# A change to a kernel

A Trainium2 kernel in Tile. Each change is traced through the code before it is run; then its result is given, and at the end why.

## The inputs

From the reference program:

~~~python
D_MODEL = 1024
BATCH = 1
SEQ = 512
DEPTH = 1
HEAD_DIM = 64
MOBA_HEADS = D_MODEL // 128
MOBA_WIDTH = MOBA_HEADS * HEAD_DIM
DIFF_HEADS = D_MODEL // 256
DIFF_QK_WIDTH = DIFF_HEADS * 2 * HEAD_DIM
DIFF_VDIM = 2 * HEAD_DIM
DIFF_WIDTH = DIFF_HEADS * DIFF_VDIM
MIX_WIDTH = MOBA_WIDTH + DIFF_WIDTH
IN_WIDTH = 4 * MOBA_WIDTH + 2 * DIFF_QK_WIDTH + 2 * DIFF_WIDTH
MOBA_BLOCK = 256
MOBA_TOPK = 3
MOBA_QCHUNK = 32
DIFF_QBLOCK = 128
NORM_EPS = 1e-6
NEG_INF = -1e30
D_MIX = D_MODEL
ATTN_HEADS = (D_MIX // 2) // HEAD_DIM
ATTN_DIM = ATTN_HEADS * HEAD_DIM
CONV_DIM = D_MIX - ATTN_DIM
CONV_K = 3
IDX_HEADS = 8
IDX_DIM = 64
IDX_SCALE = (IDX_DIM ** -0.5) * (IDX_HEADS ** -0.5)
TOPK_KEYS_MAX = 256
QUERY_BLOCK = 128
ROPE_THETA = 500000.0
ROPE_DIM = HEAD_DIM // 4
N_EXPERTS = 64
TOP_K_EXPERTS = 8
EXPERT_DIM = 256
SHARED_DIM = 256
ROUTED_SCALE = 2.5
DISPATCH_BLOCK = 128
EPS = 1e-6
IN_COLS = sum(IN_SPLITS)
_drawn_inputs = setup_inputs
def setup_inputs(seed=0):
    out = dict(first_inputs(seed))
    for name, value in second_inputs(seed + 1).items():
        if name != "x":
            out[name + "_2"] = value
    return out
def setup_inputs(seed=0):
    import zlib
    import numpy as np
    out = dict(_drawn_inputs(seed))
    spreads = {}
    factors = {'moba_q_norm': 5.265,
     'moba_k_norm': 5.834,
     'diff_q_norm': 3.587,
     'diff_k_norm': 3.969,
     'lambda_q2': 4.835,
     'lambda_k2': 6.013,
     'diff_subln': 3.134,
     'norm1_g_2': 2.971,
     'q_norm_g_2': 37.983,
     'k_norm_g_2': 42.063,
     'kidx_norm_g_2': 30.119,
     'lambda_q1': 4.805,
     'lambda_k1': 6.612,
     'norm2_g_2': 8.0,
     'router_bias_2': 8.0}
    for name, (base, spread) in spreads.items():
        noise = np.random.default_rng([zlib.crc32(name.encode()), seed]).standard_normal(out[name].shape)
        drawn = base * np.exp(spread * noise) if base else spread * noise
        out[name] = __import__('jax').numpy.asarray(drawn.astype(out[name].dtype))
    for name, factor in factors.items():
        out[name] = (out[name] * factor).astype(out[name].dtype)
    return out
~~~

## The kernel

This version passes the check below. Parts that the changes do not touch are left out, as marked.

~~~python
import math
from contextlib import ExitStack
import numpy as np
import concourse.bass as bass
import concourse.tile as tile
from concourse import mybir
F32 = mybir.dt.float32
F32R = mybir.dt.float32r
I32 = mybir.dt.int32
BF16 = mybir.dt.bfloat16
ET = mybir.EngineType
AF = mybir.ActivationFunctionType
# ... lines 13 to 22 left out
class K:
    def __init__(self, ctx, tc, A, out, taps=None):
# ... lines 25 to 27 left out
        self.RA, self.RB, self.TL, self.only2 = 3, 2, 4, False
        self.R = self.RA + self.RB
# ... lines 30 to 32 left out
    def rsqrt(self, y, a, n, name="rs"):
        V = self.nc.vector
        sh = self.small.tile([128, n], I32, name=name + "_i")
        t = self.small.tile([128, n], F32, name=name + "_t")
        V.tensor_scalar(sh, a.bitcast(I32), 1, None, op0=OP.logical_shift_right)
        V.tensor_scalar(y.bitcast(I32), sh, -1.0, float(0x5F3759DF), op0=OP.mult, op1=OP.add)
# ... lines 39 to 56 left out
    def proj_nat(self, xh, xl, pieces, ncol=512, acc=None, quarters=range(4), first=None):
        nc = self.nc
        acc = acc or [self.ps.tile([128, 512], F32, name="acc", bufs=4) for _ in range(NT)]
        for q in quarters:
            hi, lo = first if first and q == 0 else self.wsplit(pieces, ncol, q)
            self.pump(self.rate)
            for t in range(NT):
                ts = slice(t * 128, (t + 1) * 128)
# ... lines 65 to 70 left out
    def proj_T(self, xh, xl, pieces, ncol=512):
        nc = self.nc
        ne = -(-ncol // 128)
        acc = [self.ps.tile([128, 512], F32, name="acc", bufs=4) for _ in range(ne)]
        for q in range(4):
            hi, lo = self.wsplit(pieces, ncol, q)
            self.pump(self.rate)
            for e in range(ne):
                m = min(128, ncol - e * 128)
                es = slice(e * 128, e * 128 + m)
# ... lines 81 to 94 left out
    def scale_rows(self, dst, src, r):
        nc = self.nc
        for cs in (slice(0, 512), slice(512, D)):
# ... lines 98 to 118 left out
    def qk_norm(self, acc, parts, name, rope=None, row=None):
# ... lines 120 to 167 left out
    def stack(self, qn, nq, nk, first=0):
        nc, big = self.nc, self.big
        qs, ks, kl = [], [], []
        for j in range((nq + nk) // 2):
# ... lines 172 to 183 left out
            else:
                k = big.tile([128, 2, 512], F32R, name="kT", bufs=2)
                l = big.tile([64, 2, 512], F32R, name="kX", bufs=2)
                for h in range(2):
                    at, other = slice(h * 64, (h + 1) * 64), slice((1 - h) * 64, (2 - h) * 64)
# ... lines 189 to 194 left out
    def softmax_rows(self, i, qT, kT, kX, bias, P):
# ... lines 196 to 198 left out
        qs = slice(i * 128, (i + 1) * 128)
# ... lines 200 to 240 left out
    def consts(self):
        nc, ctx, tc, A = self.nc, self.ctx, self.tc, self.A
        c = self.c = ctx.enter_context(tc.tile_pool(name="consts", bufs=1))
        self.ps1 = ExitStack()
        self.ps = self.ps1.enter_context(tc.tile_pool(name="ps", bufs=1, space=PSUM, reuse_waits="tile"))
# ... lines 246 to 269 left out
    def block1(self):
# ... lines 271 to 282 left out
        for cs in (slice(0, 512), slice(512, D)):
# ... lines 284 to 291 left out
        self.bg, self.rate = [], 1
        moT = self.b1b.tile([128, 4, 512], F32, name="moT", bufs=1)
        don = self.b1b.tile([128, NT, 4, 128], F32, name="don", bufs=1)
        def tables():
# ... lines 296 to 318 left out
            self.bg = [self.ada_gen(j) for j in range(6)]
# ... lines 320 to 330 left out
        def moba_unit(u, V, acc=None):
            acc = acc or self.proj_nat(hh, hl, pq(0, u))
            qn = self.qk_norm(acc, [(slice(0, 4), gm, True), (slice(4, 8), None, True)], "m", row=(self.rx, self.rx2))
# ... lines 334 to 341 left out
        def diff_unit(u, V):
            acc = self.proj_nat(hh, hl, pq(4 * H, u))
            qn = self.qk_norm(acc, [(slice(0, 4), gd, True), (slice(4, 8), None, True)], "d", row=(self.rx, self.rx2))
# ... lines 345 to 368 left out
        acc = None
        with self.tc.manual_schedule(engines={ET.Activation}):
# ... lines 371 to 389 left out
        acc = self.proj_T(hh, hl, [(w, 7 * H, 512)])
# ... lines 391 to 394 left out
        acc = self.proj_T(hh, hl, [(w, 3 * H, 512)])
# ... lines 396 to 413 left out
    def block1_out(self):
# ... lines 415 to 429 left out
        for cb in range(2):
            acc = self.proj_nat(mh, ml, [(A["w_out"][0], cb * 512, 512)])
            for t in range(NT):
                v = self.x1[:, t, cb * 512:(cb + 1) * 512]
# ... lines 434 to 443 left out
    def ada_gen(self, j):
        nc, A = self.nc, self.A
        w = A["w_ada_2"][0]
        for hb in range(2):
# ... lines 448 to 451 left out
            for k in range(0, NK, 2):
# ... lines 453 to 457 left out
                yield
# ... lines 459 to 466 left out
        yield
    def pump(self, n=1):
        for _ in range(n):
            while self.bg:
                try:
                    next(self.bg[0])
                    break
                except StopIteration:
                    self.bg.pop(0)
# ... lines 476 to 501 left out
    def block2_in(self):
        nc, A = self.nc, self.A
        n1 = self.cols(A["norm1_g_2"][0], "n1")
        while len(self.ada) < 3:
            self.pump()
# ... lines 507 to 518 left out
    def block2(self):
# ... lines 520 to 528 left out
        acc = self.proj_T(hh, hl, [(w, KI, 72)], 72)
# ... lines 530 to 558 left out
        acc = self.proj_nat(hh, hl, [(w, QI, 512)])
        qn = self.qk_norm(acc, [(slice(0, 8), None, False)], "i", rope=True)
# ... lines 561 to 583 left out
        def topk():
# ... lines 585 to 588 left out
            yield
            for rd in range(16):
                for i in (1, 2, 3):
# ... lines 592 to 594 left out
                    yield
# ... lines 596 to 598 left out
            yield
        self.bg.insert(0, topk())
# ... lines 601 to 605 left out
        def unit_qk(u):
            acc = self.proj_nat(hh, hl, pq(u))
            qn = self.qk_norm(acc, [(slice(0, 4), gq, True), (slice(4, 8), gk, True)], "a", rope=True)
# ... lines 609 to 613 left out
        acc = self.proj_nat(hh, hl, [(w, V0, 512)])
# ... lines 615 to 631 left out
        while self.bg and len(self.ada) < 6:
            self.pump()
# ... lines 634 to 636 left out
        acc = self.proj_T(hh, hl, [(w, BG, 512)])
# ... lines 638 to 645 left out
        acc = self.proj_nat(mh, ml, [(A["w_out_2"][0], 0, 512)], quarters=range(2))
# ... lines 647 to 649 left out
    def block2_out(self):
        nc, A = self.nc, self.A
        mh, ml, acc = self.mix
        x2 = self.x2
        g1 = self.big.tile([128, D], F32, name="gate1")
        for cb in range(2):
            piece = [(A["w_out_2"][0], cb * 512, 512)]
            acc = self.proj_nat(mh, ml, piece) if cb else self.proj_nat(mh, ml, piece, acc=acc, quarters=range(2, 4))
            cs = slice(cb * 512, (cb + 1) * 512)
            if cb == 0:
# ... lines 660 to 664 left out
            for t in range(NT):
# ... lines 666 to 669 left out
                nc.scalar.activation(sq, x2[:, t, cs], AF.Square, accum_out=self.ssq[:, cb, t:t + 1])
# ... lines 671 to 763 left out
    def bank(self, name, i=0):
        return self.fixed(self.ps2, name, i, {"p1": 2, "y": 4}.get(name, 1), [128, 512])
    def xg(self, e):
        return self.fixed(self.px, "xg", e, self.LA + 1, [128, 16, 128])
    def w13(self, e):
        return self.fixed(self.rp if e % self.R < self.RA else self.rpb[e % self.R], "w13_", e, self.R, [128, 2, NK, 256])
    def w2t(self, e):
        return self.fixed(self.rp if e % self.R < self.RA else self.rpb[e % self.R] if e % self.R == self.RA else self.rpd, "w2t_", e, self.R, [128, 2, D])
    def load_static(self):
        nc, A = self.nc, self.A
        for e in range(self.RA):
            for j, name in enumerate(("w1_2", "w3_2")):
                nc.sync.dma_start(self.w13(e)[:, j], A[name][0, e].rearrange("(p k) f -> p k f", k=NK))
                yield
            nc.sync.dma_start(self.w2t(e), A["w2_2"][0, e].rearrange("(k p) d -> p k d", p=128))
            yield
# ... lines 780 to 788 left out
    def load_place(self, e, part):
        nc = self.nc
        c = nc.values_load(self.clsi[0:1, e:e + 1], engines=(ET.SP,), min_val=0, max_val=len(self.ARMS) - 1,
                           skip_runtime_bounds_check_because="a sum of comparisons")
        with self.tc.If(c > 0):
            ev = nc.values_load(self.ordi[0:1, e:e + 1], engines=(ET.SP,), min_val=0, max_val=63,
# ... lines 795 to 799 left out
    def pace(self, ap):
        if len(self.loads) >= self.THR:
            self.nc.values_load(self.loads[-self.THR].bitcast(I32), engines=(ET.SP,),
# ... lines 803 to 806 left out
    def h2_rows(self, big, keep):
# ... lines 808 to 810 left out
        wrh, wrl = self.wr
        ss = self.small.tile([128, NT], F32, name="ss")
        r = self.small.tile([128, NT], F32, name="r")
        nc.vector.tensor_tensor(ss, self.ssq[:, 0], self.ssq[:, 1], op=OP.add)
        nc.vector.tensor_scalar(ss, ss, 1.0 / D, EPS, op0=OP.mult, op1=OP.add)
        self.rsqrt(r, ss, NT)
        dg = big.tile([128, NT, 128], F32, name="dg")
        for t in range(NT):
            nc.vector.tensor_scalar(dg[:, t], self.ident, r[:, t:t + 1], None, op0=OP.mult)
        hh = keep.tile([128, NK, 512], F32R, name="hh2")
        hl = keep.tile([128, NK, 512], F32R, name="hl2")
        pl = self.bank("lp")
        banks = [("p1", 0), ("p1", 1), ("pt", 0), ("y", 0), ("y", 1), ("y", 2), ("y", 3)]
        for k in range(NK + 2):
            if k in self.XR:
                t, eng = self.XR[k]
                xn = big.tile([128, D], F32, name="xn", bufs=3)
                if eng:
                    nc.scalar.activation(xn, x2[:, t], AF.Copy, scale=r[:, t:t + 1])
                else:
                    nc.gpsimd.tensor_scalar(xn, x2[:, t], r[:, t:t + 1], None, op0=OP.mult)
                nc.sync.dma_start(self.h2d[t * 128:(t + 1) * 128], xn)
            if k < NK:
                p = self.bank(*banks[k % len(banks)])
                for t in range(NT):
                    nc.tensor.matmul(p[:, t * 128:(t + 1) * 128], x2[:, t].rearrange("p (i b) -> p b i", b=NK)[:, k],
                                     dg[:, t], start=True, stop=True)
                f = big.tile([128, 512], F32, name="hTf", bufs=2)
                n2k, s2k = self.n2c[:, k:k + 1], self.s2c[:, k:k + 1]
                nc.scalar.activation(hh[:, k], p, AF.Identity, scale=n2k, bias=s2k)
                if k in self.FD:
                    nc.vector.tensor_scalar(f, p, n2k, s2k, op0=OP.mult, op1=OP.add)
                else:
                    nc.scalar.activation(f, p, AF.Identity, scale=n2k, bias=s2k)
                nc.vector.tensor_tensor(hl[:, k], f, hh.bitcast(F32)[:, k], op=OP.subtract)
            if k >= 2:
                j = k - 2
                nc.tensor.matmul(pl[:64], wrh[:, j], hh[:, j], start=(j == 0), stop=False)
                nc.tensor.matmul(pl[:64], wrl[:, j], hh[:, j], start=False, stop=False)
                nc.tensor.matmul(pl[:64], wrh[:, j], hl[:, j], start=False, stop=(j == 7))
        lt = self.keep.tile([64, 512], F32, name="lt")
        nc.scalar.activation(lt, pl[:64], AF.Sigmoid)
        self.hT = hh, hl
        return lt
    def route(self, big, lt):
        nc, V = self.nc, self.nc.vector
        self.lab("router")
# ... lines 858 to 864 stand in the diff
        V.tensor_tensor(bs, p[:, :, :64], self.rb[:, None, :].to_broadcast([128, NT, 64]), op=OP.add)
        mr = big.tile([128, NT, 64], F32, name="rmr")
        mk = big.tile([128, NT, 64], BF16, name="rmk")
        m8 = big.tile([128, NT, 8], F32, name="rm8")
        for t in range(NT):
            V.max(m8[:, t], bs[:, t])
            V.match_replace(mr[:, t], m8[:, t], bs[:, t], -3e38)
        V.tensor_tensor(mk, mr, bs, op=OP.not_equal)
        RA = self.RA
        p3 = self.bank("p1", 1).rearrange("p (t e) -> p t e", t=NT)
        self.positions(p3[:, :, :RA], mk[:, :, :RA])
        self.lab("counts")
        pc = self.bank("p1", 0)
        for t in range(NT):
            nc.tensor.matmul(pc[:, :64], self.onesb, mk[:, t], start=(t == 0), stop=(t == NT - 1))
        for t in range(NT):
            nc.tensor.matmul(pc[:64, 64:65], mk[:, t], self.onesb[:, 0:1], start=(t == 0), stop=(t == NT - 1))
        pm = self.bank("pt")
        for t in range(NT):
# ... lines 884 to 890 stand in the diff
        V.tensor_reduce(gs, gt, AX.X, OP.add)
        V.scalar_tensor_tensor(self.posm[:, :, :RA], p3[:, :, :RA], 1.0, mk[:, :, :RA], op0=OP.add, op1=OP.mult)
        self.lists(0, "a", slice(0, 2))
        V.reciprocal(gs, gs)
        V.tensor_scalar(gs, gs, 2.5, None, op0=OP.mult)
# ... lines 896 to 902 stand in the diff
        pg = self.bank("pt")
        for t in range(NT):
# ... lines 905 to 914 stand in the diff
        nc, V, RA = self.nc, self.nc.vector, self.RA
        ccol = cnt[:64, 64:65]
        key = big.tile([64, 64], F32, name="key")
        V.scalar_tensor_tensor(key, cnt[:64, :64], 64.0, self.iota64[:64], op0=OP.mult, op1=OP.subtract)
        kc = big.tile([64, 1], F32, name="kc")
        V.scalar_tensor_tensor(kc, ccol, 64.0, self.tcol[:64], op0=OP.mult, op1=OP.subtract)
        gtm = big.tile([64, 64], F32, name="gtm")
        gtn = big.tile([64, 64], F32, name="gtn")
        r_, n_, m_, ih, ia, u_, pl_ = [big.tile([64, 1], F32, name=f"w{i}") for i in range(7)]
        V.tensor_scalar(gtm, key, kc, None, op0=OP.is_gt)
        V.tensor_scalar(gtn, cnt[:64, :64], 0.0, None, op0=OP.is_gt)
        V.tensor_reduce(r_, gtm[:, RA:], AX.X, OP.add)
        V.tensor_reduce(n_, gtn[:, RA:], AX.X, OP.add)
        V.tensor_scalar(m_, n_, float(self.TL), 0.0, op0=OP.subtract, op1=OP.max)
        V.scalar_tensor_tensor(ih, r_, 2.0, m_, op0=OP.mult, op1=OP.is_lt)
        V.tensor_tensor(ia, r_, m_, op=OP.is_lt)
        V.scalar_tensor_tensor(u_, r_, -1.5, m_, op0=OP.mult, op1=OP.add)
        V.tensor_tensor(ia, ia, ih, op=OP.subtract)
        V.tensor_scalar(u_, u_, 2.0, -1.0, op0=OP.mult, op1=OP.add)
        V.tensor_tensor(ih, ih, r_, op=OP.mult)
        V.tensor_tensor(u_, u_, ia, op=OP.mult)
        V.scalar_tensor_tensor(u_, r_, float(RA), u_, op0=OP.add, op1=OP.add)
        V.tensor_tensor(pl_, u_, ih, op=OP.add)
        V.tensor_copy(pl_[:RA], self.tcol[:RA])
        oh = big.tile([64, 64], F32, name="oh64")
# ... lines 940 to 955 stand in the diff
        V.tensor_copy(self.ordi, pc[0:1, 192:256])
        cs_ = big.tile([1, 64], F32, name="cslot")
        V.tensor_copy(cs_, pc[0:1, 256:320])
        V.tensor_copy(self.cnti, cs_)
        self.classes(big, self.clsi[:, RA:], cs_[:, RA:])
        mn = big.tile([1, 2], F32, name="cmax")
        V.tensor_reduce(mn[:, 0:1], cs_, AX.X, OP.max)
        V.tensor_scalar(mn[:, 1:2], n_[0:1], float(RA), None, op0=OP.add)
        V.tensor_copy(self.maxn, mn)
        V.scalar_tensor_tensor(self.posm[:, :, RA:], pp[:, :, RA:64], 1.0, mkP[:, :, RA:], op0=OP.add, op1=OP.mult)
        return oh
    def gates(self, big, gT, oh):
        nc, RA = self.nc, self.RA
        self.lab("gates")
        pq = self.bank("pt").rearrange("p (t e) -> p t e", t=NT)
        for t in range(NT):
            nc.tensor.matmul(pq[:, t, :64], gT[:, t * 128:(t + 1) * 128], oh, start=True, stop=True)
        self.gate_parts(big, pq[:, :, RA:64], slice(RA, 64))
    def positions(self, out, mk):
        for t in range(NT):
            for u in range(t + 1):
                self.nc.tensor.matmul(out[:, t], self.trib if u == t else self.onesb, mk[:, u], start=(u == 0),
                                      stop=(u == t))
    def gate_parts(self, big, g, es):
        V = self.nc.vector
        n = es.stop - es.start
        for i in range(3):
            V.tensor_copy(self.rh[:, :, es, 2 + i], g)
            if i < 2:
                f = big.tile([128, NT, 64], F32, name="gsp", bufs=2)[:, :, :n]
                V.tensor_tensor(f, g, self.rh[:, :, es, 2 + i], op=OP.subtract)
                g = f
    def classes(self, big, out, cnt):
        V = self.nc.vector
        n = cnt.shape[1]
        more = big.tile([1, 64, len(self.ARMS) - 1], F32, name="more", bufs=1)[:, :n]
        cls = big.tile([1, 64], F32, name="cls", bufs=1)[:, :n]
        V.tensor_tensor(more, cnt[:, :, None].to_broadcast(list(more.shape)),
                        self.upto[:, None, :].to_broadcast(list(more.shape)), op=OP.is_gt)
        V.tensor_reduce(cls, more, AX.X, OP.add)
        V.tensor_copy(out, cls)
    def lists_a(self, cols, ws):
        for w, c in zip(ws, cols):
            o = self.fixed(self.pa, "oh", w, self.OH, [128, NT, 256], BF16)
            for t in range(NT):
                self.nc.vector.tensor_scalar(o[:, t], self.iota256, c[:, t:t + 1], None, op0=OP.is_equal)
    def lists_b(self, ws, rh):
        nc, V = self.nc, self.nc.vector
        L = self.bank("lp")[:, 0:40].rearrange("p (w b v) -> p w b v", w=4, b=2)
        for w in ws:
            o = self.fixed(self.pa, "oh", w, self.OH, None)
# ... lines 1007 to 1010 left out
    def lists_c(self, ws, tab):
        nc, V = self.nc, self.nc.vector
        W = ws.stop - ws.start
        L = self.bank("lp")[:, 0:40].rearrange("p (w b v) -> p w b v", w=4, b=2)[:, ws]
        sb = lambda name, n: self.fixed(self.pa, name, 0, 1, [128, 4, 2] + n)[:, ws]
# ... lines 1016 to 1029 left out
        V.tensor_copy(tab[128, 1], g)
    def lists_d(self, ws, tab):
        nc, V = self.nc, self.nc.vector
        W = ws.stop - ws.start
        r32, r64 = (self.fixed(self.pa, n, 0, 1, None)[:, ws] for n in ("l_r32", "l_r64"))
        P = self.bank("pt")
        p32 = P[:, 64:64 + 12 * W].rearrange("p (w b v) -> p w b v", w=W, b=2)
        p64 = P[:, 128:128 + 4 * W].rearrange("p (w b v) -> p w b v", w=W, b=2)
        nc.tensor.matmul(p32, self.sel[32], r32, start=True, stop=True)
        nc.tensor.matmul(p64, self.sel[64], r64, start=True, stop=True)
        V.tensor_scalar(tab[32, 0], p32[:, :, :, :4], 4.0, self.sub4, op0=OP.mult, op1=OP.add)
        V.tensor_copy(tab[32, 1], p32[:, :, :, 4:6])
        V.tensor_scalar(tab[64, 0], p64[:, :, :, 0], 2.0, self.sub2, op0=OP.mult, op1=OP.add)
        V.tensor_copy(tab[64, 1], p64[:, :, :, 1])
    def lists(self, c, what, ws=slice(0, 4)):
        tab = {k: v[:, 4 * c + ws.start:4 * c + ws.stop] for k, v in self.tab.items()}
        self.lab(f"lists{c}")
        for w in range(ws.start, ws.stop):
            if "a" in what:
                self.lists_a([self.posm[:, :, 4 * c + w]], [w])
            if "b" in what:
                self.lists_b([w], lambda w, t: self.rh[:, t, 4 * c + w])
        if "c" in what:
            self.lists_c(ws, tab)
        if "d" in what:
            self.lists_d(ws, tab)
    def split(self, loads, eng, times=None):
        nc, big = self.nc, self.keep
        raw = big.tile([128, 256], F32, name="wsr", bufs=6)
        hi = big.tile([128, 256], F32R, name="wsh", bufs=6)
        lo = big.tile([128, 256], F32R, name="wsl", bufs=6)
        for c0, n, ap in loads:
            nc.sync.dma_start(raw[:, c0:c0 + n], ap)
        if times is not None:
            eng.tensor_tensor(raw, raw, times, op=OP.mult)
        nc.scalar.activation(hi, raw, AF.Copy)
        eng.tensor_tensor(lo, raw, hi.bitcast(F32), op=OP.subtract)
        return hi, lo
    def shared_split(self, i):
        A = self.A
        if i < 16:
            h, k = divmod(i, NK)
            loads = [(j * 128, 128, A[n][0].rearrange("(p k) f -> p k f", k=NK)[:, k, h * 128:(h + 1) * 128])
                     for j, n in enumerate(("ws1_2", "ws3_2"))]
            times = None
        else:
            c, k = divmod(i - 16, 2)
            cs = slice(c * 256, (c + 1) * 256)
# ... lines 1078 to 1091 stand in the diff
                a = acc[2 * h + j]
# ... lines 1093 to 1127 stand in the diff
        for s in range(sum(arm) // 32):
            self.nc.gpsimd.indirect_dma_start(
                out=st["xg"][:, s], out_offset=None, in_=h2v,
                in_offset=bass.IndirectOffsetOnAxis(ap=st["tab"][32, 0][:, s // 4, s % 4:s % 4 + 1], axis=0),
                bounds_check=4 * T - 1, oob_is_err=False)
    def turn(self, st, arm):
        for s in range(sum(arm) // 32):
            self.nc.vector.transpose(st["xT"][:, :, s * 32:(s + 1) * 32],
                                     st["xg"][:, s].rearrange("p (j k) -> p k j", j=32))
    def scale(self, st, arm):
        for k in range(NK if arm else 0):
            x = st["xT"][:, k, :sum(arm)]
            self.nc.scalar.activation(x, x, AF.Identity, scale=self.n2c[:, k:k + 1], bias=self.s2c[:, k:k + 1])
    def first(self, st, arm):
        nc, xT, w13 = self.nc, st["xT"], st["w13"]
        p = [self.bank("p1", j) for j in range(2)]
        if not arm:
            return
        if arm[0] < 128:
            S = arm[0] // 32
            for s in range(S):
                for k in range(NK):
                    for q in range(4):
                        nc.tensor.matmul(p[0][q * 32:(q + 1) * 32, s * 128:(s + 1) * 128], xT[:, k, s * 32:(s + 1) * 32],
                                         w13[:, :, k].rearrange("p j (c q i) -> p q j c i", c=2, q=4)[:, q],
                                         start=(k == 0), stop=(k == NK - 1))
            pv = p[0][:, :S * 128].rearrange("p (s j f) -> p j s f", s=S, j=2)
            h = st["h"][:, :S * 64]
            hv = h.rearrange("p (s f) -> p s f", s=S)
            nc.scalar.activation(hv, pv[:, 0], AF.Silu)
            nc.vector.tensor_tensor(hv, pv[:, 1], hv, op=OP.mult)
            for s in range(S):
                nc.vector.transpose(st["hT"][:, :, s * 32:(s + 1) * 32],
                                    h[:, s * 64:(s + 1) * 64].rearrange("p (c i) -> p c i", c=2))
            return
        n = sum(arm)
        for j in range(2):
            for f in range(2):
                for k in range(NK):
                    nc.tensor.matmul(p[j][:, f * n:(f + 1) * n], w13[:, j, k, f * 128:(f + 1) * 128], xT[:, k, :n],
                                     start=(k == 0), stop=(k == NK - 1))
            pv = p[j][:, :2 * n].rearrange("p (f n) -> p f n", f=2)
            h = st["hT"][:, :, :n]
            if j == 0:
                nc.scalar.activation(h, pv, AF.Silu)
            else:
                nc.vector.tensor_tensor(h, pv, h, op=OP.mult)
    def second(self, st, arm):
        nc, tc, hT, w2t = self.nc, self.tc, st["hT"], st["w2t"]
        prev, bank = [], 0
        for b, v in enumerate(arm):
# ... lines 1179 to 1187 left out
            for o in range(0, w, 512):
                y = self.bank("y", bank)
                bank += 1
# ... lines 1191 to 1194 left out
                nc.vector.scalar_tensor_tensor(ys[:, o:o + ww], y[:, :ww], gate,
                                               self.g2[v][:, o:o + ww], op0=OP.mult, op1=OP.mult)
            if prev:
                nc.gpsimd.memset(self.fixed(self.pa, "spacer", 0, 1, [1, 1]), 0.0)
            s = nc.gpsimd.indirect_dma_start(
                out=self.accd.rearrange("t (a f) -> (t a) f", a=m),
                out_offset=bass.IndirectOffsetOnAxis(ap=ix, axis=0),
                in_=ys[:, :w], in_offset=None, compute_op=OP.add,
                bounds_check=m * T - 1, oob_is_err=False)
            for o in prev:
                tc.declare_no_dep(s.ins, o.ins, reason="an expert has a token once")
            prev.append(s)
    def rows(self, e):
        return self.xg(e).rearrange("p (s a) b -> p s (a b)", s=8)
    def tiles(self, e):
        fixed, pa, pb = self.fixed, self.pa, self.pbs[e % 2]
        return {"w13": self.w13(e), "w2t": self.w2t(e),
                "xT": fixed(pb, "xT", e, 2, [128, NK, 256]),
                "h": fixed(pb, "h", e, 2, [128, 128]),
                "hT": fixed(pa, "hT", e, 2, [128, 2, 256]),
                "ys": lambda: [fixed(self.pd, "ys", 2 * e + b, self.YS, [128, D]) for b in range(2)] + [fixed(self.pd, "yt", 0, 1, [128, 256])]}
    def arms(self, e, engines):
        for i in self.tc.Switch({g: self.st[e]["c"] for g in engines}, len(self.ARMS)):
            yield self.ARMS[i]
    def make(self, i):
        self.lab(f"make{i}")
        st = self.st[i] = {"tab": {k: v[:, i] for k, v in self.tab.items()}, "xg": self.rows(i)}
        st["c"] = self.nc.values_load(self.clsi[0:1, i:i + 1], min_val=0, max_val=len(self.ARMS) - 1,
                                      engines=(ET.PE, ET.Activation, ET.DVE, ET.Pool),
                                      skip_runtime_bounds_check_because="a sum of comparisons")
        for arm in self.arms(i, (ET.Pool,)):
            self.gather(st, arm)
    def turned(self, e):
        self.lab(f"turn{e}")
        self.st[e].update(self.tiles(e))
        for arm in self.arms(e, (ET.DVE,)):
            self.turn(self.st[e], arm)
    def scaled(self, e):
        for arm in self.arms(e, (ET.Activation,)):
            self.scale(self.st[e], arm)
    def firsts(self, e):
        self.lab(f"first{e}")
        for arm in self.arms(e, (ET.PE, ET.Activation, ET.DVE)):
            self.first(self.st[e], arm)
    def experts(self):
        nc, tc = self.nc, self.tc
        lab, LA = self.lab, self.LA
        st, arms = self.st, self.arms
# ... lines 1243 to 1248 stand in the diff
                if LA < i < 64:
                    self.make(i)
                e = i - LA
                if 0 < e < 64:
                    self.turned(e)
                    self.scaled(e)
                e = i - LA - 1
                if 0 <= e < 64:
                    if e:
                        self.firsts(e)
                    if e + self.R < 64:
                        lab(f'load{e + self.R}')
                        self.load_place(e + self.R, 0)
                e = i - LA - 2
                if 0 <= e < 64:
                    lab(f'second{e}')
                    for arm in arms(e, (ET.PE, ET.DVE, ET.Pool)):
                        self.second(st[e], arm)
                    if e + self.R < 64:
                        lab(f'load{e + self.R}')
                        self.load_place(e + self.R, 1)
                c, r = divmod(i - LA, 4)
                if c + 2 < 16 and r > 0:
                    self.lists(c + 2, "b", slice(r - 1, r))
                if c + 1 < 16:
                    if r == 0:
                        self.lists(c + 1, "b", slice(3, 4))
                        self.lists(c + 1, "c")
                    elif r == 1:
                        self.lists(c + 1, "d")
                if c + 2 < 16:
                    self.lists(c + 2, "a", slice(r, r + 1))
        cmax = nc.values_load(self.maxn[0:1, 0:1], min_val=0, max_val=T,
                              skip_runtime_bounds_check_because="counts of 512 tokens")
        with tc.If(cmax > 256):
            turn = self.pd.tile([128, 1], F32, name="o_turn")
            nc.vector.memset(turn, -1.0)
            with tc.For_i(0, 64, 1) as ev:
                nc.vector.tensor_scalar(turn, turn, 1.0, None, op0=OP.add)
                self.overflow(ev, turn)
    def overflow(self, ev, turn):
        nc, tc, big, V = self.nc, self.tc, self.pd, self.nc.vector
        c = nc.values_load(self.cnti[0:1, bass.ds(ev, 1)], min_val=0, max_val=T,
                           skip_runtime_bounds_check_because="counts of 512 tokens")
        with tc.If(c > 256):
            x = nc.values_load(self.ordi[0:1, bass.ds(ev, 1)], min_val=0, max_val=63, engines=(ET.SP,),
                               skip_runtime_bounds_check_because="an index of 64 experts")
            self.load13(x, self.w13(0))
            self.load2(x, self.w2t(0))
            at = self.fixed(big, "o_at", 0, 1, [128, 64])
            V.tensor_scalar(at, self.iota64, turn, None, op0=OP.is_equal)
            pr = self.fixed(self.pd, "ys", 0, self.YS, None)[:, :NT * 64].rearrange("p (t e) -> p t e", t=NT)
            pos = self.fixed(big, "o_pos", 0, 1, [128, NT])
            rf = self.fixed(big, "o_rf", 0, 1, [128, NT, 5])
            rb = self.fixed(big, "o_rb", 0, 1, [128, NT, 5], BF16)
            atb = at[:, None, :].to_broadcast([128, NT, 64])
            V.tensor_tensor(pr, self.posm, atb, op=OP.mult)
            V.tensor_reduce(pos, pr, AX.X, OP.add)
            V.tensor_scalar(pos, pos, -256.0, None, op0=OP.add)
            for i in range(5):
                V.tensor_tensor(pr, self.rh[:, :, :, i], atb, op=OP.mult)
                V.tensor_reduce(rf[:, :, i], pr, AX.X, OP.add)
            V.tensor_copy(rb, rf)
            tab = {(32, 0): self.fixed(big, "o_ix32", 0, 1, [128, 1, 2, 4], I32),
                   (32, 1): self.fixed(big, "o_gt32", 0, 1, [128, 1, 2, 2])}
            for v in (64, 128):
                tab[v, 0] = self.fixed(big, f"o_ix{v}", 0, 1, [128, 1, 2], I32)
                tab[v, 1] = self.fixed(big, f"o_gt{v}", 0, 1, [128, 1, 2])
            self.lists_a([pos], [0])
            self.lists_b([0], lambda w, t: rb[:, t])
            self.lists_c(slice(0, 1), tab)
            self.lists_d(slice(0, 1), tab)
            st = {"tab": {k: v[:, 0] for k, v in tab.items()}, "xg": self.rows(0), **self.tiles(0)}
            arm = (128, 128)
            self.gather(st, arm)
            self.turn(st, arm)
            self.scale(st, arm)
            self.first(st, arm)
            self.second(st, arm)
    def phase2(self, pool):
        ctx, tc, nc = self.ctx, self.tc, self.nc
        self.OH, self.YS, self.THR, self.loads = 2, 4, 2, []
        RA = self.RA
        LAB.clear()
        self.st = {}
        self.ps1.close()
        self.ps2 = ctx.enter_context(tc.tile_pool(name="ps2", bufs=1, space=PSUM, reuse_waits="tile"))
# ... lines 1336 to 1347 stand in the diff
                    lt = self.h2_rows(big, keep)
# ... lines 1349 to 1393 stand in the diff
        self.x1d = nc.dram_tensor("x1_scratch", (T, D), F32, kind="Internal").ap().rearrange("(t p) d -> p t d", p=128)
        self.adad = nc.dram_tensor("ada_scratch", (1, 6 * D), F32, kind="Internal").ap()
        self.consts()
        self.moe_setup()
        self.bg, self.rate = [], 0
        right = lambda name: pool(name, side="right")
        if self.only2:
            self.ada = {j: self.A["ada"][0, j * D:(j + 1) * D] for j in range(6)}
            self.mt = ctx.enter_context(right("mt"))
            self.rp = ctx.enter_context(right("ring"))
            self.xr = ExitStack()
            self.x2 = self.xr.enter_context(right("x2")).tile([128, NT, D], F32, name="x2")
            self.moe_tables()
            for _ in self.load_static():
                pass
            nc.sync.dma_start(self.x2, self.A["x2"])
            nc.sync.dma_start(self.accd.rearrange("(t p) d -> p t d", p=128), self.x2)
            self.rt = self.xr.enter_context(right("rt"))
            with pool("tmp") as tp:
                self.moe_rows(self.rt)
                for cb in range(2):
                    for t in range(NT):
                        sq = tp.tile([128, 512], F32, name="sq", bufs=2)
                        nc.scalar.activation(sq, self.x2[:, t, cb * 512:(cb + 1) * 512], AF.Square,
                                             accum_out=self.ssq[:, cb, t:t + 1])
            self.phase2(pool)
            return
        with ExitStack() as p1:
            self.pc = p1.enter_context(pool("pc"))
            self.small = p1.enter_context(tc.tile_pool(name="small", bufs=2, reuse_waits="tile"))
            self.consts1()
            self.wp = p1.enter_context(pool("wp"))
            self.hp = p1.enter_context(pool("hp"))
            ada = p1.enter_context(ExitStack())
            self.ap = ada.enter_context(pool("ada"))
            with pool("b1b") as self.b1b:
                with pool("b1") as self.big:
                    self.block1()
                xr = ExitStack()
                self.x1 = xr.enter_context(right("x1")).tile([128, NT, D], F32, name="x1")
                with pool("b1o") as self.big:
                    self.block1_out()
            with pool("b2i") as self.big:
                self.block2_in()
            xr.close()
            with pool("b2") as self.big:
                self.block2()
            self.mt = ctx.enter_context(right("mt"))
            self.rp = ctx.enter_context(right("ring"))
            self.xr = ExitStack()
            self.x2 = self.xr.enter_context(right("x2")).tile([128, NT, D], F32, name="x2")
            ada.close()
            self.rt = self.xr.enter_context(right("rt"))
            with pool("b2o") as self.big:
                self.moe_tables()
                self.bg, self.rate = [self.load_static()], 1
                with tc.manual_schedule(engines={ET.SP}):
                    self.block2_out()
                    while self.bg:
                        self.pump()
        self.phase2(pool)
def model_kernel(tc, A, out, taps=None, only2=False):
    with ExitStack() as ctx:
# ... lines 1457 to 1477 left out
~~~

## The check

Each version is built for the chip and then run in the instruction-level simulator with its race detector on. The run must end, and the outputs must be finite and agree with the reference within bounds. A version can fail by a data race, a semaphore race, a deadlock, NaN or inf, wrong values, a read of memory that it has not written, or a refusal by the build. The simulator fills memory that was never written with NaN and refuses most reads of bytes that still belong to an earlier tile. Tile gives a tile its slot at its first write; tiles of one tag take their slots in the order in which the code first writes them, while other ready work may be reordered; a deadlock over slots is found when the kernel is built. The race detector takes semaphore waits and drains, with what follows from them, as order. Queue order serves between TensorE's matmuls and transposes, except in the row-tile case below; on another engine it does not order a compute instruction's write after an earlier compute instruction's read, whatever the distance. It also counts as data races, when nothing orders them, two engines on one PSUM bank and 32-partition quadrant, reads included; two matmuls from different row tiles of one tiling mode into one bank and quadrant; and two Pool instructions in which different Q7 cores both read or both write the same 16 partitions, the cores being counted from each operand's start partition. A wait on an engine's compute instruction covers its earlier compute instructions. Most reads of SBUF or PSUM bytes last written under another tensor's name are refused, padding included.

## Change 1, to the kernel above

~~~diff
--- before.py
+++ after.py
@@ -858,7 +858,6 @@
         p = self.bank("pt").rearrange("p (t e) -> p t e", t=NT)
         for t in range(NT):
             nc.tensor.transpose(p[:, t, :64], lt[:, t * 128:(t + 1) * 128], self.ident[:64, :64])
-        self.pump(self.PU[0])
         sc = big.tile([128, NT, 64], F32, name="rsc")
         nc.scalar.activation(sc, p[:, :, :64], AF.Copy)
         bs = big.tile([128, NT, 64], F32, name="rbs")
@@ -884,7 +883,6 @@
             nc.tensor.matmul(pm[:64, t * 128:(t + 1) * 128], mk[:, t], self.identb, start=True, stop=True)
         mkT = big.tile([64, 512], BF16, name="mkT")
         nc.scalar.activation(mkT, pm[:64], AF.Copy)
-        self.pump(self.PU[1])
         gt = big.tile([128, NT, 64], F32, name="rgt")
         gs = big.tile([128, NT], F32, name="rgs")
         V.tensor_tensor(gt, mk, sc, op=OP.mult)
@@ -896,7 +894,7 @@
         V.tensor_tensor(gt, gt, gs[:, :, None].to_broadcast([128, NT, 64]), op=OP.mult)
         self.gate_parts(big, gt[:, :, :RA], slice(0, RA))
         self.lists(0, "b", slice(0, 2))
-        self.lists(0, "a", slice(2, RA))
+        self.lists(0, "ab", slice(2, RA))
         cnt = big.tile([128, 65], F32, name="cnt")
         V.tensor_copy(cnt, pc[:, :65])
         self.classes(big, self.clsi[:, :RA], cnt[0:1, :RA])
@@ -905,10 +903,7 @@
             nc.tensor.transpose(pg[:64, t * 128:(t + 1) * 128], gt[:, t], self.ident)
         gT = big.tile([64, 512], F32, name="gT")
         nc.scalar.activation(gT, pg[:64], AF.Copy)
-        self.pump(self.PU[2])
-        self.lists(0, "b", slice(2, RA))
         self.lists(0, "c", slice(0, RA))
-        self.pump(self.PU[3])
         self.lists(0, "d", slice(0, RA))
         return mkT, cnt, gT, pc
     def places(self, big, mkT, cnt, pc):
@@ -940,16 +935,13 @@
         V.tensor_scalar(oh, self.iota64[:64], pl_, None, op0=OP.is_equal)
         ohb = big.tile([64, 64], BF16, name="ohb")
         V.tensor_copy(ohb, oh)
-        self.pump(self.PU[4])
         pk = self.bank("p1", 1).rearrange("p (t e) -> p t e", t=NT)
         for t in range(NT):
             nc.tensor.matmul(pk[:, t, :64], mkT[:, t * 128:(t + 1) * 128], ohb, start=True, stop=True)
         nc.tensor.matmul(pc[0:1, 192:256], self.tcol[:64], oh, start=True, stop=True)
         nc.tensor.matmul(pc[0:1, 256:320], ccol, oh, start=True, stop=True)
-        self.pump(self.PU[5])
         mkP = big.tile([128, NT, 64], BF16, name="mkP")
         nc.scalar.activation(mkP, pk[:, :, :64], AF.Copy)
-        self.pump(self.PU[6])
         pp = self.bank("p1", 1).rearrange("p (t e) -> p t e", t=NT)
         self.positions(pp[:, :, RA:64], mkP[:, :, RA:])
         self.lab("order")
@@ -1078,14 +1070,16 @@
             loads, times = [(0, 256, A["ws2_2"][0][k * 128:(k + 1) * 128, cs])], self.g2[128][:, cs]
         if i < 24:
             self.ws[i] = self.split(loads, self.nc.gpsimd if i in self.SP else self.nc.vector, times)
-    def shared(self):
+    def shared_first(self):
         self.lab("shared")
         nc, w = self.nc, self.ws
         hh, hl = self.hT
-        sh, sl = [self.keep.tile([128, 2, 512], F32R, name=n) for n in ("sh", "sl")]
+        sh, sl = self.sT = [self.keep.tile([128, 2, 512], F32R, name=n) for n in ("sh", "sl")]
         acc = [self.bank("y", i) for i in range(4)]
         for i in range(16):
             h, k = divmod(i, NK)
+            if i not in w:
+                self.shared_split(i)
             hi, lo = w[i]
             for j in range(2):
                 js = slice(j * 128, (j + 1) * 128)
@@ -1093,35 +1087,36 @@
                 nc.tensor.matmul(a, hi[:, js], hh[:, k], start=(k == 0), stop=False)
                 nc.tensor.matmul(a, hi[:, js], hl[:, k], start=False, stop=False)
                 nc.tensor.matmul(a, lo[:, js], hh[:, k], start=False, stop=(k == 7))
-                if j == 0:
-                    self.shared_split(i + self.SA)
-                yield
             if k == 7:
                 sg = self.fixed(self.pa, "hT", h, 2, [128, 2, 256]).rearrange("p a b -> p (a b)")
                 nc.scalar.activation(sg, acc[2 * h], AF.Silu)
                 nc.vector.tensor_tensor(sg, acc[2 * h + 1], sg, op=OP.mult)
                 nc.scalar.activation(sh[:, h], sg, AF.Copy)
                 nc.vector.tensor_tensor(sl[:, h], sg, sh.bitcast(F32)[:, h], op=OP.subtract)
+    def shared_second(self):
+        nc, w = self.nc, self.ws
+        sh, sl = self.sT
+        for i in range(16, 22):
+            if i not in w:
+                self.shared_split(i)
         for cb in range(2):
             for k in range(2):
+                if (cb, k) in ((0, 1), (1, 0)):
+                    self.shared_split(22 + cb)
                 for t in range(NT):
                     ts = slice(t * 128, (t + 1) * 128)
-                    y = acc[t]
+                    y = self.bank("y", t)
                     for c in range(2):
                         hi, lo = w[16 + 4 * cb + 2 * c + k]
                         yc = y[:, c * 256:(c + 1) * 256]
                         nc.tensor.matmul(yc, sh[:, k, ts], hi, start=(k == 0 and c == 0), stop=False)
                         nc.tensor.matmul(yc, sh[:, k, ts], lo, start=False, stop=False)
                         nc.tensor.matmul(yc, sl[:, k, ts], hi, start=False, stop=(k == 1 and c == 1))
-                    if t == 0:
-                        for i in ((20, 21), (22,), (23,), ())[2 * cb + k]:
-                            self.shared_split(i)
                     if k == 1:
                         ys = self.fixed(self.pa, "hT", t, 2, None).rearrange("p a b -> p (a b)")
                         cs = slice(cb * 512, (cb + 1) * 512)
                         nc.scalar.activation(ys, y, AF.Copy)
                         nc.gpsimd.dma_start(self.accd[ts, cs], ys, accum_op=OP.add)
-                    yield
     ARMS = [(), (32,), (64,), (128,), (128, 32), (128, 64), (128, 64, 32), (128, 128)]
     def gather(self, st, arm):
         h2v = self.h2d.rearrange("t (a f) -> (t a) f", a=4)
@@ -1243,6 +1238,7 @@
         nact = nc.values_load(self.maxn[0:1, 1:2], min_val=0, max_val=64,
                               skip_runtime_bounds_check_because="a count of 64 experts")
         with ExitStack() as nest:
+            nest.enter_context(tc.manual_schedule())
             for i in range(LA, 64 + LA + 2):
                 if i >= 12 and i % 4 == 0:
                     nest.enter_context(tc.If(nact > i - LA - 2))
@@ -1336,12 +1332,10 @@
         right = lambda name: ctx.enter_context(pool(name, side="right"))
         kept = ExitStack()
         self.keep = kept.enter_context(pool("p2k"))
-        order = ExitStack()
-        order.enter_context(tc.manual_schedule())
         with pool("p2r") as low:
             with pool("p2t") as keep:
                 with pool("p2h") as big, tc.tile_pool(name="small2", bufs=1, reuse_waits="tile") as self.small:
-                    self.ws, self.SP, self.FD, self.SA = {}, range(16), (1, 3, 5, 7), 5
+                    self.ws, self.SP, self.FD, self.SA = {}, range(5), (1, 3, 5, 7), 5
                     self.XR = {0: (0, 0), 1: (1, 0), 3: (2, 1), 5: (3, 1)}
                     for i in range(self.SA):
                         self.shared_split(i)
@@ -1349,45 +1343,32 @@
                 self.xr.close()
                 self.px, self.pa = right("px"), right("pa")
                 self.pbs = [right("pb0")]
-                nc.gpsimd.memset(self.xg(0), 0.0)
-                self.bg, self.PU, pu = [self.shared()], [3, 3, 3, 3, 3, 3, 3], self.pump
+                for e in range(3):
+                    nc.gpsimd.memset(self.xg(e), 0.0)
                 mkT, cnt, gT, pc = self.route(low, lt)
-                self.make(0)
-                nc.gpsimd.memset(self.xg(1), 0.0)
                 oh = self.places(low, mkT, cnt, pc)
-                self.make(1)
-                nc.gpsimd.memset(self.xg(2), 0.0)
-                self.make(2)
-                pu(3)
-                self.gates(low, gT, oh)
-                self.turned(0)
-                pu(6)
-                self.scaled(0)
-                self.lists(0, "a", slice(RA, 4))
-                pu(6)
-                self.lists(0, "b", slice(RA, 4))
-                self.lists(0, "c", slice(RA, 4))
-                self.lists(1, "a", slice(0, 1))
-                while self.bg:
-                    pu()
+                self.shared_first()
+                for e in range(3):
+                    self.make(e)
             self.rpb = {RA: right("ringb")}
             self.load_place(RA, 0)
             self.load_place(RA, 1)
             self.pbs.append(right("pb1"))
+            self.shared_second()
+            self.gates(low, gT, oh)
+            self.lists(0, "abcd", slice(RA, 4))
+            self.lists(1, "ab", slice(0, 3))
+            self.lists(1, "a", slice(3, 4))
+        self.turned(0)
+        self.scaled(0)
         kept.close()
         self.rpb[RA + 1] = right("ringc")
         self.rpd = right("ringd")
         self.load_place(RA + 1, 0)
         self.load_place(RA + 1, 1)
         self.firsts(0)
-        self.lists(0, "d", slice(RA, 4))
-        self.lists(1, "a", slice(1, 2))
-        self.lists(1, "b", slice(0, 2))
-        self.lists(1, "a", slice(2, 4))
-        self.lists(1, "b", slice(2, 3))
         self.pd = right("pd")
         self.experts()
-        order.close()
     def build(self):
         ctx, tc, nc = self.ctx, self.tc, self.nc
         pool = lambda name, **k: tc.tile_pool(name=name, bufs=1, reuse_waits="tile", **k)
~~~

### Trace

1. Hunks in order.
   - `route`: drops `self.pump(self.PU[0..3])`. List 2 of chunk 0 becomes `"ab"` (tag `oh`, bank `lp`), ahead of `cnt`.
   - `places`: drops pumps `PU[4..6]`.
   - `shared` becomes `shared_first` (y banks 0-3, `wsr/wsh/wsl`, `hT`, `sh/sl`) and `shared_second` (y banks, `accd`). Both are plain methods.
   - `experts`: `tc.manual_schedule()` is entered only around the expert loop.
   - `phase2`: the outer manual schedule goes and `SP` becomes `range(5)`. Three memsets of `xg` come first. `make`, `gates`, `turned`, `scaled` and the lists are reordered.

2. Names. Seven pumps used `PU`: four in `route` and three in `places`. All are deleted, with `PU`, `pu` and `order`. Nothing printed still reads them. `self.sT` is set in `shared_first`, which runs before `shared_second`. `self.ws` and `self.SA` are set before `h2_rows`. Closed.

3. Split slots in the first half. `wsh` has 6 buffers.
   - Splits 0-4 are made up front. At i=5, `if i not in w` makes split 5 in slot 5.
   - i=6 takes slot 0, whose tile 0 was last read by the i=0 matmuls, already written in the code. At i=15, slot 3 follows tile 9, also spent.
   - Only the lookahead is gone, so no tile is written while an older holder of its slot still has a read to come.

4. Split slots in the second half.
   - Splits 16-21 take slots 4,5,0,1,2,3. Their previous holders are 10-15, all read in `shared_first`.
   - Block (0,0) reads `w[16]` and `w[18]`. At (0,1), split 22 takes slot 4, where 16 was. 16 is spent, since (0,1) reads 17 and 19.
   - At (1,0), split 23 takes slot 0, where 18 was, spent by (0,0). (1,0) reads 20 and 22; (1,1) reads 21 and 23.
   - Does any split wait on a later matmul? No: each holder's last read precedes the split. No slot cycle.

5. Operands of the splits. Indices 5-15 move from Pool to DVE: `eng.tensor_tensor(lo, raw, hi.bitcast(F32), op=OP.subtract)`, SBUF to SBUF. Splits from 16 already ran there with the same shapes. The Trainium skill ("VectorE: DVE Perf Modes") warns about two SBUF inputs starting in different quadrants. `raw` and `hi` both start at partition 0. Legal.

6. Accumulation in the y banks.
   - In `shared_first` each of the four banks holds one [128,512] group, k=0 starting and k=7 stopping. h=0 uses banks 0,1 and h=1 uses 2,3.
   - In `shared_second` bank t starts at (k=0,c=0). The c=1 columns follow with `start=False`. The Trainium skill ("PSUM — Partial Sum Buffer") says the start clears bits over the whole bank, so c=1 overwrites first and then adds.
   - Could freer scheduling put c=1 before the start? For cb=0, c=0 needs split 16 and c=1 needs 18. For cb=1 they are 20 and 22, and both wait for the ACT copy out of bank t. The code gives c=0 first and its data is ready first. The printed code suggests no inversion, though an edge between disjoint columns is not shown. A small residual doubt stays.

7. Same question for `pc`: group `pc[:, :64]`, then `pc[:64, 64:65]`, whose start clears quadrants 0 and 1. Both read the same `mk`, written by one instruction, so readiness does not favour the second. `positions` likewise runs complete groups per t. Interleaving would give wrong sums, but nothing printed makes the later group ready first.

8. `hT` sharing.
   - `sg` uses slots h=0,1. `ys` in `shared_second` uses t%2, with shape None after `sg` has created both slots.
   - ACT writes `ys`, then a Pool DMA adds it to `accd`. At t=2, slot 0 is rewritten after the t=0 DMA read it; this is a tracked access.
   - `firsts(0)` writes slot 0 later still. Closed by the same tile identity.

9. Lifetime of `hh2/hl2`. They live in `p2t`. `shared_first` is called inside that pool and is their last reader. `shared_second` reads only `sh`, `sl` and `w`, all in `p2k`, which closes after `scaled(0)`. `ringb` opens after `p2t` ends, as before. No read outlives its pool.

10. `gates` now runs after `p2t` closes. `gT` and `oh` are tiles of `low` (`p2r`), still open at that indentation. It writes `rh` for RA:64, and its readers `lists(0, "abcd", slice(3, 4))` and `lists(1, ...)` follow. `posm` for RA: is written at the end of `places`. Sources precede reads.

11. Lists by hand, `OH`=2.
    - `route`: a0,a1 fill `oh` slots 0,1; b0,b1 read them. Then a2 fills slot 0 and b2 reads it. `gate_parts(... slice(0, RA))` has already filled `rh` columns 0-2. c and d cover 0:3.
    - Later: a3,b3,c,d for window 3. Chunk 1: a0,b0,a1,b1,a2,b2, then a3 in slot 1.
    - First loop trip: i=LA gives c=0,r=0, so `lists(1,"b",slice(3,4))` reads slot 1, which holds a3. Then `lists(1,"c")` runs and `lists(2,"a",slice(0,1))` uses slot 0. The old version ended in the same state: b0-b2 done, a3 pending.
    - `lists_c` on chunk 0 has read `lp` windows 0:3 before chunk 1 rewrites them. Lines 1016-1029 are left out, but their windows do not change.

12. Gathers. `make(0..2)` need `clsi` and `tab`. Chunk 0 windows 0-2 are complete at the end of `route`, and `clsi[:, :RA]` is written there. The loop makes i>LA, and the phase prepares 0,1,2, so LA=2 and `xg` has 3 slots. All three are memset before any gather, so rows that bounds checking skips hold zeros. No first read of unwritten bytes.

13. Turned and scaled. `turned(0)` calls `tiles(0)`: `pb0`, `w13(0)` from `rp`, and `hT` in `pa`, all open. `xg(0)` is next overwritten by `make(3)` in the loop, after this use. `firsts(0)` reads `xT` after `scaled(0)`, in place per k. Closed.

14. Schedule scope. `nest` enters the manual schedule first, so the `If` blocks stacked on it close first and nesting is sound. `overflow` is now outside it. Its `spacer` memset between two scatters is no longer pinned by the manual order, and `declare_no_dep` removes the edge between the scatters. The scatters address different tokens of one expert. What the spacer is for is not printed; this path runs only for a count above 256. It is a possible weakness, not a shown fault.

15. Space. No tile grows. `sh`, `sl` and six split buffers stay in `p2k`, and pools on both sides open in the same sequence: `px/pa/pb0`, `ringb`, `pb1`, then `ringc/ringd/pd` after `kept` closes. No sum is needed.

16. Weighing. Slots, lists and pool lifetimes all close. The riskiest new accesses are splits 22 and 23 reusing the slots of 16 and 18. They are closed by `if (cb, k) in ((0, 1), (1, 0))`, which places each after its holder's last matmul. The doubts left are the freer order of groups sharing a bank (steps 6, 7) and the unpinned overflow path (step 14), neither shown to fail. The forecast is that the version passes.

Verdict before the run: it passes the check (chance of passing: 77 in 100).

### Result

The version passed the check.

## Why change 1 passed

A near version read memory that it had not written, or went out of bounds:

~~~text
RuntimeError: Attempt to read data for sbuf tensor rh_6137 (id: 1180) accessed memory that's potentially conflicting with
  - P_5835 (line 225, 
~~~

From that version to this one:

~~~diff
--- before.py
+++ after.py
@@ -889,9 +889,11 @@
         V.tensor_reduce(gs, gt, AX.X, OP.add)
         V.scalar_tensor_tensor(self.posm[:, :, :RA], p3[:, :, :RA], 1.0, mk[:, :, :RA], op0=OP.add, op1=OP.mult)
-        self.lists(0, "ab", slice(0, RA))
+        self.lists(0, "a", slice(0, 2))
         V.reciprocal(gs, gs)
         V.tensor_scalar(gs, gs, 2.5, None, op0=OP.mult)
         V.tensor_tensor(gt, gt, gs[:, :, None].to_broadcast([128, NT, 64]), op=OP.mult)
         self.gate_parts(big, gt[:, :, :RA], slice(0, RA))
+        self.lists(0, "b", slice(0, 2))
+        self.lists(0, "ab", slice(2, RA))
         cnt = big.tile([128, 65], F32, name="cnt")
         V.tensor_copy(cnt, pc[:, :65])
~~~

The easiest place to break is `rh` in `route`. `lists` with "b" hands `self.rh[:, t, 4 * c + w]` to `lists_b`. In the printed code only `gate_parts` writes its gate parts, through `V.tensor_copy(self.rh[:, :, es, 2 + i], g)` (entries 2 to 4 of the five). So "b" for windows 0 to 2 must follow `self.gate_parts(big, gt[:, :, :RA], slice(0, RA))`.

The passing version has that order. Only "a", which reads `posm`, comes early for windows 0 and 1. `self.lists(0, "b", slice(0, 2))` and the line this change widens, `self.lists(0, "ab", slice(2, RA))`, come after the gates. For window 3, `self.gates(low, gT, oh)` precedes `self.lists(0, "abcd", slice(RA, 4))`.

The near version called `self.lists(0, "ab", slice(0, RA))` before `gate_parts`. Its message refuses a read of `rh_6137` in memory conflicting with `P_5835`, likely a softmax `P` tile of an earlier block whose bytes `rh` took over. The deciding rule comes from the check's text and the message: most reads of SBUF or PSUM bytes last written under another tensor's name are refused. The reader is likely the matmul in the left-out lines of `lists_b`.

On a chip. No chip run of this version is shown, and a pass in the simulator leaves that open.

The trace in hindsight. The forecast was right. Step 11 decided it: it places a2 and b2 after "`gate_parts(... slice(0, RA))` has already filled `rh` columns 0-2", the order the near version broke; step 10 does the same for `gates`. Step 16 nevertheless ranks splits 22 and 23 as riskiest.

Step 9 is false in "`shared_second` reads only `sh`, `sl` and `w`, all in `p2k`": for splits 16 to 23 it also reads `self.g2[128][:, cs]` as `times`, and it uses `hT` from `pa`.

Step 12 infers LA=2, whose assignment is left out; step 11 leans on left-out lines of `lists_c`. The pass settles the group order of steps 6 and 7 for this build in the simulator. The unpinned overflow path of step 14 is in the passing version; whether any input entered it is not shown.

To carry over. When a list step is moved or merged across the code that fills its operand table, split it by what each part reads ("a" reads `posm`, "b" reads `rh`) and check that every column read has been written under that name first.
